# A change to a kernel

A Trainium2 kernel in Tile. Each change is traced through the code before it is run; then its result is given, and at the end why.

## The inputs

From the reference program:

~~~python
D_MODEL = 1024
BATCH = 1
SEQ = 512
DEPTH = 2
DEC_BATCH = 8
DEC_SEQ = 4
PAST_LEN = 4096
PAGE_SIZE = 128
N_MIXERS = 2
N_CONV_LAYERS = (DEPTH + 1) // 2
N_RET_LAYERS = DEPTH // 2
CONV_WIDTH = 3
N_HEADS = 4
QK_DIM = D_MODEL
HEAD_DK = QK_DIM // N_HEADS
V_DIM = 2 * D_MODEL
HEAD_DV = V_DIM // N_HEADS
RET_IN = 2 * QK_DIM + 2 * V_DIM
CHUNK = 128
D_FF = -(-8 * D_MODEL // (3 * 256)) * 256
RMS_EPS = 1e-6
GN_EPS = 1e-6
ROPE_BASE = 10000.0
kernel_name = "hybrid_shortconv_retention_decode_step"
_drawn_inputs = setup_inputs
def setup_inputs(seed: int = 0) -> dict:
    key = jax.random.key(seed)
    ks = jax.random.split(key, 16)
    nrm = jax.random.normal
    D = D_MODEL
    return {
        "x_prompt": nrm(ks[0], (BATCH, SEQ, D), jnp.float32),
        "x_sample": nrm(ks[1], (DEC_BATCH, DEC_SEQ, D), jnp.float32),
        "state_conv": nrm(ks[2], (N_CONV_LAYERS, DEC_BATCH, CONV_WIDTH - 1, D), jnp.float32),
        "state_ret": 0.5 * nrm(ks[3], (N_RET_LAYERS, DEC_BATCH, N_HEADS, HEAD_DK, HEAD_DV), jnp.float32),
        "norm_mix": 1.0 + 0.02 * nrm(ks[4], (DEPTH, D), jnp.float32),
        "norm_ffn": 1.0 + 0.02 * nrm(ks[5], (DEPTH, D), jnp.float32),
        "conv_w_in": nrm(ks[6], (N_CONV_LAYERS, D, 3 * D), jnp.float32) * D ** -0.5,
        "conv_w": nrm(ks[7], (N_CONV_LAYERS, CONV_WIDTH, D), jnp.float32) * CONV_WIDTH ** -0.5,
        "conv_w_out": nrm(ks[8], (N_CONV_LAYERS, D, D), jnp.float32) * D ** -0.5,
        "ret_w_in": nrm(ks[9], (N_RET_LAYERS, D, RET_IN), jnp.float32) * D ** -0.5,
        "ret_gn": 1.0 + 0.02 * nrm(ks[10], (N_RET_LAYERS, V_DIM), jnp.float32),
        "ret_w_out": nrm(ks[11], (N_RET_LAYERS, V_DIM, D), jnp.float32) * V_DIM ** -0.5,
        "ffn_w_gate": nrm(ks[12], (DEPTH, D, D_FF), jnp.float32) * D ** -0.5,
        "ffn_w_up": nrm(ks[13], (DEPTH, D, D_FF), jnp.float32) * D ** -0.5,
        "ffn_w_down": nrm(ks[14], (DEPTH, D_FF, D), jnp.float32) * D_FF ** -0.5,
        "final_norm": 1.0 + 0.02 * nrm(ks[15], (D,), jnp.float32),
    }
def setup_inputs(seed=0):
    import zlib
    import numpy as np
    out = dict(_drawn_inputs(seed))
    spreads = {}
    factors = {'norm_ffn': 3.157, 'ret_gn': 7.439, 'final_norm': 2.848}
    for name, (base, spread) in spreads.items():
        noise = np.random.default_rng([zlib.crc32(name.encode()), seed]).standard_normal(out[name].shape)
        drawn = base * np.exp(spread * noise) if base else spread * noise
        out[name] = __import__('jax').numpy.asarray(drawn.astype(out[name].dtype))
    for name, factor in factors.items():
        out[name] = (out[name] * factor).astype(out[name].dtype)
    return out
~~~

## The kernel

This version passes the check below. Parts that the changes do not touch are left out, as marked.

~~~python
from contextlib import ExitStack
import concourse.bass as bass
import concourse.tile as tile
from concourse import mybir
from concourse._compat import with_exitstack
F32 = mybir.dt.float32
F32R = mybir.dt.float32r
AF = mybir.ActivationFunctionType
ALU = mybir.AluOpType
P = 128
D = 1024
KT = D // P
SEQ = 512
NB = 8
DS = 4
NS = NB * DS
T = SEQ + NS
HT = T // 2
NH = 4
DV = 512
# ... lines 21 to 27 left out
NCONST = 512 + 32 + 2 * P + 4 * P + 2
NVEC = 80
NSLOT = NB * (2 + DS)
TS = NSLOT + SEQ
# ... lines 32 to 41 left out
def hybrid_decode_kernel(ctx: ExitStack, tc: tile.TileContext, a: dict, o: dict):
    nc = tc.nc
    const = ctx.enter_context(tc.tile_pool(name="const", bufs=1))
# ... lines 45 to 64 left out
    def each(fn, pt, *aps):
        if isinstance(pt, list):
            for hf in range(2):
                fn(pt[hf][:, :HT], *[ap[:, hf, :] for ap in aps])
        else:
            fn(pt[:, :, :HT], *aps)
    cb = const.tile([P, NCONST], F32, tag="cb", name="cb")
    mask_p = cb[:, 0:512]
    mask_s = cb[:, 512:544]
    ident = cb[:, 544 : 544 + P]
    mean_w = cb[:, 672 : 672 + P]
    mask_r = cb[:, 1312:1314]
# ... lines 77 to 96 left out
    R = resid.tile([P, 2, HT], F32, tag="R", name="R")
# ... lines 98 to 126 left out
    def project(pt, wh, wl, off, ah, al, first=True, last=True, ks=None, hfs=(0, 1), weave=iter(())):
        ks = list(ks or range(len(ah)))
        for k in ks:
            c = slice(off + k * P, off + (k + 1) * P)
            for i, (w, act) in enumerate(((wh, ah), (wh, al), (wl, ah))):
                for hf in hfs:
                    last_product[0] = nc.tensor.matmul(
                        half(pt, hf)[:, :HT],
                        w[:, c],
                        act[k][:, hf * HT : (hf + 1) * HT],
# ... lines 137 to 176 left out
    def rms_scale(sample=False, pt=None, rest=4):
# ... lines 178 to 195 left out
        for tt, hf, at, lo, hi in (
            (0, 0, 0, 0, P), (1, 0, P, 0, P), (2, 0, 2 * P, 0, HT - 2 * P),
            (2, 1, 0, HT - 2 * P, P), (3, 1, 3 * P - HT, 0, P), (4, 1, SEQ - HT, P - NS, P),
# ... lines 199 to 252 left out
        return {
            1: part(p1, 0), 2: part(p1, 1), 6: part(p2, 0), 5: part(p2, 1),
            7: part(p3, 0), 4: part(p3, 1), 3: part(p4, 0),
        }
    OPERAND = {1: 0, 5: 1, 2: 2, 3: 3, 7: 4, 6: 5, 4: 6}
    class Job:
        def __init__(self, srcs, operand, sw, take, sums=False):
            self.srcs, self.operand, self.sw, self.take, self.sums = srcs, operand, sw, take, sums
        order = (6, 5, 2)
        weave = iter(())
        def prepare(self, adding=False):
            self.w = weights7(*self.srcs, self.sw, adding, self.sums)
        def product(self, out, which, first):
            wh, wl = self.w[which]
            for k in range(KP):
                c = slice(k * P, (k + 1) * P)
                bh, bl = self.operand(k, which)
                for i, (w, b) in enumerate(((wh, bh), (wh, bl), (wl, bh))):
                    last = nc.tensor.matmul(
                        out, w[:, c], b,
                        start=(first and k == 0 and i == 0), stop=(k == KP - 1 and i == 2),
                        skip_group_check=True,
                    )
                if which not in (5, 6, 2):
                    with tc.issue_after(last.ins):
                        next(self.weave, None)
        def begin(self):
            self.a = bank()[:, :HT]
            self.product(self.a, 1, True)
            self.take("u1", self.a)
        def middle(self):
            for which in self.order:
                if which == 6:
                    self.product(self.a, 6, False)
                    self.take("u2", self.a)
                elif which == 5:
                    self.c = bank()[:, :HT]
                    self.product(self.c, 5, True)
                else:
                    self.b = bank()[:, :HT]
                    self.product(self.b, 2, True)
                    self.take("c11", self.b)
            self.product(self.a, 7, False)
            self.take("u3", self.a)
            self.take("c22", self.c)
        def end(self):
            self.product(self.a, 4, False)
            self.take("c21", self.a)
            self.product(self.c, 3, False)
            self.take("c12", self.c)
    def run(jobs, order, after, steps):
        jobs[0].order = order
        jobs[0].begin()
        jobs[0].weave = jobs[1].weave = steps
        for i, job in enumerate(jobs):
            nxt = jobs[i + 1] if i + 1 < len(jobs) else None
            if nxt is not None:
                nxt.prepare()
            job.middle()
            if nxt is not None:
                nxt.begin()
            job.end()
            after(i)
    last_snapshot = [None]
    def summed(dst, finish):
        def take(what, src):
            d = dst()
            at = {"1": d[:, 0, :HT], "2": d[:, 0, HT:], "3": d[:, 1, HT:]}
            if what[0] == "u":
                last_snapshot[0] = nc.scalar.activation(at[what[1]], src, AF.Copy)
            elif what != "c21":
                d = at[{"c11": "1", "c12": "2", "c22": "3"}[what]]
                nc.vector.tensor_add(d, d, src)
            finish(what, src)
        return take
    wide("mmss")
    with ExitStack() as c0:
        low = c0.enter_context(tc.tile_pool(name="cv0", bufs=1, reuse_waits="tile"))
        sw = c0.enter_context(tc.tile_pool(name="cvs", bufs=1, reuse_waits="tile"))
        tp = c0.enter_context(tc.tile_pool(name="cv", bufs=4, reuse_waits="tile"))
# ... lines 333 to 338 stand in the diff
            parts = [slice(0, P), slice(P, KP * P), slice(KP * P, KT * P)]
            nc.sync.dma_start(x[0], a["xT"][0])
            nc.scalar.dma_start(vec, a["vec"])
            pieces[0][2](parts[0])
            pieces[1][2](parts[0], nc.scalar)
            queued = last_load[0]
            pieces[2][2](parts[0])
            with tc.issue_after(queued.ins):
                nc.scalar.activation(R[:, 0, 0:1], ones[:, 0:1], AF.Silu)
            wm = bank()
            for _ in range(WARM):
                nc.tensor.matmul(wm[:, :P], ones, ones, start=True, stop=True)
            steps = [lambda c=slice(hf * HT, (hf + 1) * HT): split_x(0, g_mix(0, 0), c) for hf in range(2)]
            steps[1:1] = [lambda: pieces[0][3](parts[0])]
            steps += [lambda p=p: p[3](parts[0]) for p in pieces[1:]]
            for kt in range(1, KT):
                steps.append(lambda kt=kt: split_x(kt, g_mix(0, kt)))
                nc.sync.dma_start(x[kt], a["xT"][kt])
                if kt in (1, 3):
                    for p in pieces:
                        p[2](parts[1 + kt // 3])
                        steps.append(lambda p=p, kt=kt: p[3](parts[1 + kt // 3]))
            last = steps[0]()
# ... lines 362 to 368 stand in the diff
            pts = [psum() for _ in range(3)]
            for kt in range(KT):
                for p, pt in zip(pieces, pts):
                    project(pt, p[0], p[1], 0, xh, xl, kt == 0, kt == KT - 1, ks=[kt])
            return pts
        def products(f, js, weave=iter(())):
            pts = []
            for j in js:
                wh, wl = load_piece(a["cvin"][3 * f + j], KT * P)
                pt = psum()
                project(pt, wh, wl, 0, xh, xl, weave=weave)
                pts.append(pt)
            return pts
        sums = {}
        def operand_sums(k):
            f = fs[k]
            for j in range(2):
                kt = k + j * KP
                nc.scalar.activation(f[:, 2 * j : 2 * j + 2, :], halves(x[kt]), AF.Copy, scale=g_mix(0, kt))
            b11, b12, b21, b22 = [f[:, j, :] for j in range(4)]
            nc.vector.tensor_sub(b11, b12, b11)
            nc.vector.tensor_sub(b12, b22, b12)
            nc.vector.tensor_sub(b22, b22, b11)
            nc.vector.tensor_sub(b21, b21, b22)
            sums[k] = [one.tile([P, 4, HT], F32R, tag=f"{t}{k}", name=nm(t)) for t in ("oh", "ol")]
            split(*sums[k], f)
        def operand(k, which):
            if which in (1, 2, 3):
                kt, c = k + (KP if which > 1 else 0), slice(HT, T) if which == 3 else slice(0, HT)
                return xh[kt][:, c], xl[kt][:, c]
            return [t[:, {5: 0, 7: 1, 4: 2, 6: 3}[which], :] for t in sums[k]]
        def temp(tag, n=T):
            return tp.tile([P, 2 * TS], F32, tag="t", name=nm(tag))[:, : 2 * n].rearrange("p (a b) -> p a b", a=2)
        def slots(t):
            return t[..., :NSLOT].rearrange("p a (b s) -> p a b s", s=6)
        def tokens(t):
            return t[:, :, SEQ:].rearrange("p a (b s) -> p a b s", s=DS)
# ... lines 406 to 415 stand in the diff
                for j in (1, 2):
                    nc.vector.scalar_tensor_tensor(
                        y[:, i, :], u[:, i, j : j + TS], w_cv(j, f + i), y[:, i, :], op0=ALU.mult, op1=ALU.add
                    )
            if scaled:
                r = R.rearrange("p a b -> p (a b)").unsqueeze(1).to_broadcast([P, 2, T])
                nc.vector.tensor_mul(y[:, :, NSLOT:], y[:, :, NSLOT:], r[:, :, :SEQ])
                nc.vector.tensor_mul(slots(y)[..., :DS], slots(y)[..., :DS], tokens(r))
            return y
        def mixed_in(b, y, f):
            nc.vector.tensor_mul(b[:, :, :SEQ], b[:, :, :SEQ], y[:, :, NSLOT:])
            nc.vector.tensor_mul(tokens(b), tokens(b), slots(y)[..., :DS])
            yhh = low.tile([P, 2, T], F32R, tag=f"y{f // 2}", name=nm("yh"))
            split(yhh, yll[:, f : f + 2, :], b)
            yh.extend(yhh[:, i, :] for i in range(2))
        yh = []
        yll = high.tile([P, KT, T], F32R, tag="yl", name="yl")
        yl = [yll[:, k, :] for k in range(KT)]
        c, b = temp("c"), temp("b")
        u = signal()
        edges(u, 0)
        steps = rms_scale()
        pts = [start()]
        for d, pt in zip((b, c), pts[0]):
            each(lambda p, di: nc.scalar.activation(di, p, AF.Copy), pt, halves(d[:, 0, :]))
        pts.append(products(1, range(3), steps))
        with ExitStack() as order:
            for last in (last_x[0], last_x[1], last_square[0]):
                order.enter_context(tc.issue_after(last.ins))
            for k in range(KP):
                operand_sums(k)
        nc.vector.tensor_mul(R2, R, R)
        for d, r, j in ((c, R2, 1), (b, R, 0)):
            nc.vector.tensor_mul(halves(d[:, 0, :]), halves(d[:, 0, :]), r)
            each(lambda p, di, ri: nc.vector.tensor_mul(di, p, ri), pts[1][j], halves(d[:, 1, :]), r)
        for i in range(2):
            ph = pts[i][2]
            nc.vector.tensor_mul(u[:, i, NSLOT + 2 : NSLOT + 2 + HT], half(ph, 0)[:, :HT], c[:, i, :HT])
            nc.vector.tensor_mul(u[:, i, NSLOT + 2 + HT :], half(ph, 1)[:, : SEQ - HT], c[:, i, HT:SEQ])
            nc.vector.tensor_mul(
                slots(u)[:, i, :, 2:], half(ph, 1)[:, SEQ - HT : HT].rearrange("p (b s) -> p b s", s=DS),
                tokens(c)[:, i],
            )
        c2, pair = temp("c"), {}
        for i in range(2):
            (pt,) = products(2 + i, [1])
            each(lambda p, di, ri: nc.vector.tensor_mul(di, p, ri), pt, halves(c2[:, i, :]), R2)
        def job(f, j):
            def take(what, src):
                if what == "c21":
                    nc.scalar.activation(pair[j][:, 1, :HT], src, AF.Copy)
                elif what == "c12" and j == 1:
                    r = sqlast.unsqueeze(1).to_broadcast([P, 2, T])
                    nc.vector.tensor_mul(pair[1], pair[1], r)
                elif what == "c12" and j == 2:
                    u = signal()
                    edges(u, f)
                    nc.vector.tensor_mul(u[:, :, NSLOT + 2 :], pair[1][:, :, :SEQ], pair[2][:, :, :SEQ])
                    nc.vector.tensor_mul(slots(u)[..., 2:], tokens(pair[1]), tokens(pair[2]))
                    pair["y"] = taps(u, f)
                elif what == "c12":
                    mixed_in(pair[0], pair["y"], f)
            def dst(fresh=[True]):
                if fresh[0]:
                    fresh[0] = False
                    pair[j] = temp("bch"[j])
                return pair[j]
            return Job([a["cvin"][3 * (f + i) + j] for i in range(2)], operand, sw, summed(dst, take), True)
        pair[1] = c2
        jobs = [job(f, j) for f in range(2, KT, 2) for j in (1, 2, 0) if f > 2 or j != 1]
        jobs[0].prepare()
# ... lines 487 to 492 stand in the diff
            project(early[-1][2], *early[-1][:2], 0, yh, yl, last=False, ks=range(KT - 2))
        for i, n in enumerate(PAIRED[0]):
            if i < 2:
                wh, wl, pt = early[i]
                project(pt, wh, wl, 0, yh, yl, first=False, ks=(KT - 2, KT - 1))
            else:
                wh, wl = load_piece(a["cvout"][n], KT * P)
                pt = psum()
                project(pt, wh, wl, 0, yh, yl)
            residual(n, pt)
    def ffn(layer, next_gain, then=None):
        with ExitStack() as c1:
            tp = c1.enter_context(tc.tile_pool(name=f"ff{layer}", bufs=4, reuse_waits="tile"))
            sw = c1.enter_context(tc.tile_pool(name=f"sw{layer}", bufs=1, reuse_waits="tile"))
            fp = c1.enter_context(tc.tile_pool(name=f"ffp{layer}", bufs=2, reuse_waits="tile"))
            one = c1.enter_context(tc.tile_pool(name=f"ffo{layer}", bufs=1, reuse_waits="tile"))
            lp = c1.enter_context(tc.tile_pool(name=f"ffl{layer}", bufs=1, reuse_waits="tile"))
            def operand_tiles(i, blocks):
                pool = lp if i == KP - 1 else one
                return [pool.tile([P, blocks, HT], F32R, tag=f"{t}{i}", name=nm(t)) for t in ("oh", "ol")]
            oh, ol = zip(*[operand_tiles(i, 7) for i in range(KP)])
            def hidden(m):
                if m == HJ - 1:
                    return [[t[0][:, 2 * i : 2 * i + 2, :].rearrange("p a b -> p (a b)") for i in range(2)] for t in (oh, ol)]
                s = m % KP
                return (xh[s], xh[s + KP]), (xl[s], xl[s + KP])
            def tail(m, g, u):
                hs, ls = hidden(m)
                for i in range(2):
                    split(hs[i], ls[i], u[:, i, :])
            blocks = {}
            def operand(kt):
                k = kt % KP
                if kt < KP:
                    blocks[k] = fp.tile([P, 5, HT], F32, tag="f", name=nm("f"))
                f = blocks[k]
                where = f[:, 0:5:4, :] if kt < KP else f[:, 2:4, :]
                nc.scalar.activation(where, halves(x[kt]), AF.Copy, scale=g_ffn(layer, kt))
                return (operands_left if kt < KP else operands_rest)(f, oh[k], ol[k])
            def gate_up(m):
                made = {}
                def tile2(tag):
                    if tag not in made:
                        made[tag] = tp.tile([P, 2, T], F32, tag="gu", name=nm(tag))
                    return made[tag]
                def gate(what, src):
                    g = tile2("g")
                    r = R.rearrange("p a b -> p (a b)").unsqueeze(1).to_broadcast([P, 2, T])
                    if what == "c21":
                        nc.scalar.activation(g[:, 1, :HT], src, AF.Copy)
                    elif what == "c12":
                        nc.vector.tensor_mul(g, g, r)
                        nc.scalar.activation(g, g, AF.Silu)
                        nc.vector.tensor_mul(g, g, r)
                def up(what, src):
                    g, u = tile2("g"), tile2("u")
                    if what == "c21":
                        nc.vector.tensor_mul(u[:, 1, :HT], src, g[:, 1, :HT])
                    elif what == "c22":
                        nc.vector.tensor_mul(u[:, 1, HT:], u[:, 1, HT:], g[:, 1, HT:])
                    elif what == "c12":
                        nc.vector.tensor_mul(u[:, 0, :], u[:, 0, :], g[:, 0, :])
                        tail(m, g, u)
                return [
                    Job(
                        [a["ffgu"][layer, 2 * j + q] for j in (m, m + HJ)],
                        lambda k, which: [t[k][:, OPERAND[which], :] for t in (oh, ol)], sw,
                        summed(lambda tag="gu"[q]: tile2(tag), (gate, up)[q]),
                    )
                    for q in range(2)
                ]
            def group_acts(ms):
                hl = [hidden(m) for m in ms]
                return [h[i] for i in range(2) for h, _ in hl], [l[i] for i in range(2) for _, l in hl]
            def group_weights(n, ms, spare=False):
                c = slice(ms[0] * P, (ms[-1] + 1) * P)
                w = wts.tile([P, 2, len(ms) * P], F32, tag="w", name=nm("w"))
                for i in range(2):
                    last_load[0] = nc.sync.dma_start(w[:, i, :], a["ffdn"][layer, i * KT + n][:, c])
                wh, wl = parts2(2 * len(ms) * P, *((fp, ("f", "f")) if spare else ()))
# ... lines 573 to 620 left out
            last = groups[-1]
            late = LATE if layer == 1 else 0
            wide("mms" if late else "smm")
            down(last, made_in[: KT - late])
            if layer == 1:
                final(last, group_acts(last), group_weights, fp, tp)
            if then is not None:
                then(tp, fp, sw, operand_tiles)
    def final(ms, acts, group_weights, fp, tp):
        ah, al = acts
        ws = [group_weights(n, ms) for n in range(KT - LATE, KT)]
        sums = {}
        def products(hf):
            c = slice(hf * HT, (hf + 1) * HT)
            for n in range(KT - LATE, KT):
                wh, wl = ws[n - KT + LATE]
                pt = [None, None]
                pt[hf] = bank()
                project(pt, wh, wl, 0, ah, al, hfs=(hf,))
                nc.vector.tensor_add(x[n][:, c], x[n][:, c], half(pt, hf)[:, :HT])
                square_sum(n, tp, "gu", 4, c=c, add=nc.vector)
                yield
        def gained(hf):
            c = slice(hf * HT, (hf + 1) * HT)
            y = [fp.tile([P, 4, HT], F32, tag="f", name=nm("ya")), tp.tile([P, 4, HT], F32, tag="gu", name=nm("yb"))]
            for kt in range(KT):
                with tc.issue_after(last_square[0].ins) if hf and kt == KT - 2 else ExitStack():
                    nc.scalar.activation(y[kt // 4][:, kt % 4, :], x[kt][:, c], AF.Copy, scale=g_fin(kt))
            return y
        def scale(hf):
            pt = bank()
            mq = pt[:, 496:499]
            for i, at in enumerate((0, P, HT - P)):
                cols = slice(hf * HT + at, hf * HT + at + P)
                last_sum[hf] = nc.tensor.matmul(mq[:, i : i + 1], sqacc[:, cols], mean_w[:, 0:1], start=True, stop=True)
            nc.vector.tensor_scalar_add(rN[:, :3], mq, EPS)
            nc.gpsimd.tensor_tensor(rN[:, :3], rN[:, :3], expo[:, :3], op=ALU.pow)
            yield
            for i, (lo, hi) in enumerate(((0, P), (0, P), (3 * P - HT, P))):
                last_spread[0] = spread(pt[:, i * P : i * P + hi - lo], i, lo, hi)
            sums[hf] = pt[:, :HT]
        def out(hf, y, w):
            yy = y[w // 2][:, w % 2 * 2 : w % 2 * 2 + 2, :]
            if w == 0:
                with tc.issue_after(last_square[0].ins):
                    nc.scalar.activation(R[:, hf, :], sums[hf], AF.Copy)
                for i in range(2):
                    nc.gpsimd.tensor_tensor(yy[:, i, :], yy[:, i, :], R[:, hf, :], op=ALU.mult)
            else:
                nc.vector.tensor_mul(yy, yy, sums[hf].unsqueeze(1).to_broadcast([P, 2, HT]))
            q = nc.sync if w % 2 else nc.scalar
            q.dma_start(o["yT"][hf][:, 2 * w : 2 * w + 2], yy)
        last_sum, last_spread = {}, [None]
        def idle(n, ins):
            with tc.issue_after(ins):
                wm = bank()
                for _ in range(n):
                    last_spread[0] = nc.tensor.matmul(wm[:, :P], ones, ones, start=True, stop=True)
        drain(products(0))
        first, second = scale(0), products(1)
        next(second)
        next(first)
        y0 = gained(0)
        drain(second)
        drain(first)
        out(0, y0, 0)
        out(0, y0, 1)
        idle(4, last_spread[0].ins)
        rest = scale(1)
        with tc.issue_after(last_spread[0].ins):
            next(rest)
        idle(5, last_sum[1].ins)
        y1 = gained(1)
        out(0, y0, 2)
        out(0, y0, 3)
        drain(rest)
        for w in range(4):
            out(1, y1, w)
    dram = ctx.enter_context(tc.tile_pool(name="dram", bufs=1, space=bass.MemoryType.DRAM))
    qk_made = [dram.tile([P, 2, T], F32, tag=f"qk{w}", name=nm("qkm")) for w in range(2)]
# ... lines 701 to 706 stand in the diff
        for part in (MADE[:KP], MADE[KP:]):
            for (wh, wl), pt in zip(ws, pts):
                first = part[0] == MADE[0]
                project(pt, wh, wl, 0, xh, xl, first, not first, ks=part, weave=iter(()) if first else steps)
        qs = []
        for dt in range(2):
            qw = load_piece(a["rtqk"][0, dt], KT * P, adding=True)
            qs.append(psum() if dt else [bank(), bank()])
            project(qs[dt], *qw, 0, xh, xl, weave=steps)
        drain(steps)
        made = [tp.tile([P, 2, T], F32, tag="gu", name=nm("qk")) for _ in range(2)]
        for which, two in ((1, pts), (0, qs)):
            for dt, pt in enumerate(two):
                each(lambda p, d: nc.scalar.activation(d, p, AF.Copy), pt, halves(made[which][:, dt, :]))
            nc.scalar.dma_start(qk_made[which], made[which])
        sums = {}
        for i, k in enumerate(MADE[::2]):
            f = fp.tile([P, 4, HT], F32, tag="f", name=nm("f"))
            with ExitStack() as order:
                for last in last_x:
                    order.enter_context(tc.issue_after(last.ins))
                for j in range(2):
                    kt = k + j * KP
                    nc.scalar.activation(f[:, 2 * j : 2 * j + 2, :], halves(x[kt]), AF.Copy, scale=g_mix(1, kt))
                b11, b12, b21, b22 = [f[:, j, :] for j in range(4)]
                nc.vector.tensor_sub(b11, b12, b11)
            nc.vector.tensor_sub(b12, b22, b12)
            nc.vector.tensor_sub(b22, b22, b11)
            nc.vector.tensor_sub(b21, b21, b22)
            sums[k] = operand_tiles((i + 1) % KP, 4)
            split(*sums[k], f)
        def operand(k, which):
            if which in (1, 2, 3):
                kt, c = k + (KP if which > 1 else 0), slice(HT, T) if which == 3 else slice(0, HT)
                return xh[kt][:, c], xl[kt][:, c]
            return [t[:, {5: 0, 7: 1, 4: 2, 6: 3}[which], :] for t in sums[k]]
        def gates(h, n):
            made = {}
            def tile2():
                if not made:
                    made[0] = tp.tile([P, 2, T], F32, tag="gu", name=nm("gate"))
                return made[0]
            def gate(what, src):
                g = tile2()
                if what == "c21":
                    nc.scalar.activation(g[:, 1, :HT], src, AF.Copy)
                elif what == "c12":
                    r = R.rearrange("p a b -> p (a b)").unsqueeze(1).to_broadcast([P, 2, T])
                    nc.vector.tensor_mul(g, g, r)
                    nc.scalar.activation(g, g, AF.Silu)
                    for i in range(2):
                        nc.scalar.activation(g[:, i, :], g[:, i, :], AF.Copy, scale=g_ret(h * 4 + n + i))
                    nc.scalar.dma_start(gate_made[h][:, n : n + 2, :], g)
            return Job([a["rtg"][h, n + i] for i in range(2)], operand, sw, summed(tile2, gate))
        jobs = [gates(h, n) for h in AHEAD for n in (0, 2)]
        jobs[0].prepare()
        run(jobs, (2, 5, 6), lambda i: None, iter(()))
    ffn(0, lambda kt: g_mix(1, kt), ahead)
    with ExitStack() as c2:
        wide("m")
        vp = c2.enter_context(tc.tile_pool(name="rtv", bufs=1, reuse_waits="tile"))
        qp = c2.enter_context(tc.tile_pool(name="rtq", bufs=1, reuse_waits="tile"))
        kp = c2.enter_context(tc.tile_pool(name="rtk", bufs=1, reuse_waits="tile"))
        tp = c2.enter_context(tc.tile_pool(name="rt", bufs=2, reuse_waits="tile"))
        one = c2.enter_context(tc.tile_pool(name="rt1", bufs=1, reuse_waits="tile"))
        sp = c2.enter_context(tc.tile_pool(name="st", bufs=3, reuse_waits="tile"))
        qm = one.tile([P, 2, 4, 2, 8], F32, tag="qm", name="qm")
        scp = one.tile([P, P], F32R, tag="scp", name="scp")
        nc.gpsimd.memset(scp.bitcast(F32), 0.0)
        nc.gpsimd.memset(qm, 0.0)
        places = one.tile([NS, 4, P], F32R, tag="places", name="places")
        with tc.issue_after(last_residual[0].ins):
            nc.vector.tensor_copy(places, cb[:NS, 800 : 800 + 4 * P].rearrange("p (w c) -> p w c", w=4))
        sum4 = one.tile([P, NS], F32R, tag="sum4", name="sum4")
        part4 = one.tile([P, 2, NS], F32, tag="part4", name="part4")
        for i in range(2):
            nc.vector.tensor_add(
                part4[:, i, :], ident[:, 2 * i * NS : (2 * i + 1) * NS], ident[:, (2 * i + 1) * NS : (2 * i + 2) * NS]
            )
        nc.vector.tensor_add(sum4, part4[:, 0, :], part4[:, 1, :])
# ... lines 787 to 809 left out
        def qk_loaded(st):
# ... lines 811 to 813 left out
            for which in (1, 0):
# ... lines 815 to 817 left out
                if which:
                    for hf in range(2):
                        c = slice(hf * HT, (hf + 1) * HT)
                        t = kp.tile([P, 2, HT], F32, tag="rt0", name=nm("rt0"), bufs=1)
# ... lines 822 to 827 left out
        def qk_project(h, st, which, dt, inside=None):
# ... lines 829 to 861 left out
        def value(h, st):
# ... lines 863 to 865 left out
            for c in range(4):
                wh, wl = load_piece(a["rtv"][h, c], 2 * DV, keep=raw)
                for k2 in range(2):
                    kt = 2 * c + k2
                    cw = slice(k2 * DV, (k2 + 1) * DV)
# ... lines 871 to 875 left out
                if c % 2:
                    with tc.issue_after(last.ins):
                        for g in range(4):
                            kt = 2 * c - 2 + g
                            nc.tensor.matmul(
                                pvs[g * NS : (g + 1) * NS, 0, :], xs[:, kt, :],
                                raw[kt // 2][:, kt % 2 * DV : (kt % 2 + 1) * DV],
# ... lines 883 to 897 left out
            v4 = tp.tile([P, 2, DV], F32R, tag="mid", name=nm("v4"), bufs=1)
# ... lines 899 to 904 left out
            v2 = [pool.tile([NS, DV], F32R, tag=f"rt{i}", name=nm("v2"), bufs=1) for i, pool in enumerate((kp, tp))]
            split(*v2, pvs[:NS, 1, :])
            vh = vp.tile([P, 4, DV], F32R, tag="vyh", name=nm("vh"), bufs=1)
            vl = swapped(h == 1, [P, 4, DV], F32R, "vl")
# ... lines 909 to 933 left out
        def state(h, st, c):
            knh, knl, k2 = st["kn"]
            vh, vl, v2 = st["v"]
            if c == 0:
                st["state"] = [bank(), bank()]
                st["mid"] = [
                    tp.tile([P, 2, DV], F32R, tag=t, name=nm("mid"), bufs=1) for t in ("rot0", "mid")
# ... lines 941 to 948 left out
            for dt, pt in enumerate(st["state"]):
                if c == 0:
                    split(st["mid"][0][:, dt, :], st["mid"][1][:, dt, :], pt)
                else:
                    so = tp.tile([P, DV], F32, tag="yn", name=nm("so"), bufs=2)
                    nc.scalar.activation(so, pt, AF.Copy)
                    nc.sync.dma_start(o["retp"][h, dt], so)
        def sample_operands(h, st):
# ... lines 957 to 960 left out
            vs = qp.tile([P, DV], F32R, tag="vs", name=nm("vs"), bufs=1)
# ... lines 962 to 968 left out
        def gate_project(h, st, n):
            if n == 0:
                st["gate"] = []
            if h == NH - 1 and n % 2 == 0:
# ... lines 973 to 984 left out
        def scores(h, st, c):
# ... lines 986 to 990 left out
            cs = slice(c * 256, (c + 1) * 256)
            for i in range(2):
                js = token_tiles(2 * c + i)
                for dt in range(2):
                    mm3(
                        pt[:, i * 256 : (i + 1) * 256], kh[:, dt, js], kl[:, dt, js],
                        qh[:, dt, cs], ql[:, dt, cs], dt == 0, dt == 1,
                    )
            sf = kp.tile([P, 384], F32, tag="rt0", name=nm("sf"), bufs=1)
            nc.vector.tensor_mul(sf[:, :256], pt[:, :256], mask_p[:, :256])
            nc.vector.tensor_mul(sf[:, 256:], pt[:, 384:], mask_p[:, :P])
            split(st["sh"][:, c, :], st["sl"][:, c, :], sf)
        def normalized(src, tag="yn"):
# ... lines 1004 to 1009 left out
            yn = tp.tile([P, DV], F32, tag=tag, name=nm("yn"), bufs=2 if tag == "yn" else 1)
# ... lines 1011 to 1027 left out
        def gated(h, st, yn, it, pt=None):
# ... lines 1029 to 1058 left out
        rets_in = a["rets"].rearrange("(g r) h d p v -> r h d p g v", r=2)
        rets_out = o["rets"].rearrange("(g r) h d p v -> r h d p g v", r=2)
        def states_load(h, st, i):
            r, dt = RD[i]
            S = st["S"][i] = sp.tile([P, 4, DV], F32, tag="S", name=nm("S"))
# ... lines 1064 to 1130 left out
        st = qk_start(0)
        qk_loaded(st)
        older = None
        for h in range(NH):
            more = h + 1 < NH
# ... lines 1136 to 1192 left out
                held_project(h, 2, single=True)
            yn3 = normalized(p3)
            if not more:
                held_project(h, 3)
            gated_pair(h, st, (yns, 4), (yn3, 3))
            if more:
                qk_project(h + 1, nxt, 0, 0)
                qk_project(h + 1, nxt, 0, 1)
            if not more:
                held_project(h, 0, False, single=True)
                held_project(h, 1, False)
                last_project(h, st)
            older, st = st, nxt
    ffn(1, None)
def _tables(np):
    half = P
    inv = np.power(np.float32(10000.0), -np.arange(half, dtype=np.float32) / np.float32(half)).astype(np.float32)
    pos = np.concatenate([np.arange(SEQ), np.tile(PAST + np.arange(DS), NB)]).astype(np.float32)
    ang = (inv[:, None] * pos[None, :]).astype(np.float32).astype(np.float64)
    rope = np.stack([np.cos(ang), np.sin(ang)]).astype(np.float32)
    tp, ts = np.arange(SEQ), np.tile(np.arange(DS), NB)
    gtab = np.zeros((NH, 2, T))
    for h in range(NH):
        g = _gamma(h)
        gtab[h, 0] = np.concatenate([g ** (tp - (SEQ - 1.0)), g ** (ts - (DS - 1.0))])
        gtab[h, 1] = np.concatenate([g ** (SEQ - 1.0 - tp), g ** (DS - 1.0 - ts)]) / 16.0
    gtab = np.ascontiguousarray(np.broadcast_to(gtab[:, None], (NH, P, 2, T))).astype(np.float32)
    cb = np.zeros((P, NCONST), np.float32)
    j = np.arange(P)
    cb[:, 0:512] = np.arange(512)[None, :] >= j[:, None]
    n = np.arange(NS)
    cb[:NS, 512:544] = (n[:, None] // DS == n[None] // DS) & (n[:, None] <= n[None])
    cb[:, 544 : 544 + P] = np.eye(P)
    cb[:, 672 : 672 + P] = 1.0 / D
    here = (n[:, None] // 8 == j[None] // 32) & (n[:, None] % 8 == j[None] % 8)
    place = (j[None] % 32) // 8
    for w, at in enumerate(((0, 2), (1,), (0, 1), (2,))):
        cb[:NS, 800 + w * P : 800 + (w + 1) * P] = here & np.isin(place, at)
    for r in range(2):
        cb[:, 1312 + r] = (j % 8) // 4 == r
    return rope, gtab, cb
def kernel(**inputs):
    import numpy as np
    import concourse.bacc as _bacc
    import concourse.tile as _tile
    from concourse import mybir as _mybir
    from concourse.bass_utils import run_bass_kernel_spmd as _run
    w = {k: np.asarray(v) for k, v in inputs.items()}
    def pieces(m, kt):
        k, n = m.shape
        return m.reshape(kt, P, n // P, P).transpose(2, 1, 0, 3).reshape(n // P, P, kt * P)
    def tiles(v):
        return v.reshape(-1, P).T
    xs = np.concatenate([w["x_prompt"].reshape(SEQ, D), w["x_sample"].reshape(NS, D)])
    rope, gtab, cb = _tables(np)
    cvin = pieces(w["conv_w_in"][0], KT).reshape(3, KT, P, D).transpose(1, 0, 2, 3).reshape(3 * KT, P, D)
    gu = np.stack(
        [
            np.stack([pieces(w["ffn_w_gate"][l], KT), pieces(w["ffn_w_up"][l], KT)], axis=1).reshape(2 * FJ, P, D)
            for l in range(2)
        ]
    )
    dn = np.stack(
        [
            np.concatenate([pieces(w["ffn_w_down"][l][s * HJ * P : (s + 1) * HJ * P], HJ) for s in range(2)])
            for l in range(2)
        ]
    )
    rin = w["ret_w_in"][0]
    q = pieces(rin[:, 0:1024], KT).reshape(NH, 2, P, D)
    k = pieces(rin[:, 1024:2048], KT).reshape(NH, 2, P, D)
    rtv = rin[:, 2048:4096].reshape(4, 2, P, NH, DV).transpose(3, 0, 2, 1, 4).reshape(NH, 4, P, 2 * DV)
    rtg = pieces(rin[:, 4096:6144], KT).reshape(NH, 4, P, D)
    rout = np.stack(
        [pieces(w["ret_w_out"][0][h * DV : (h + 1) * DV], 4) for h in range(NH)]
    ).reshape(NH, 4, 2, P, 512).transpose(0, 1, 3, 2, 4).reshape(NH, 4, P, 1024)
    vec = np.concatenate(
        [
            tiles(w["norm_mix"]), tiles(w["norm_ffn"]), tiles(w["conv_w"][0]), tiles(w["ret_gn"][0]),
            tiles(w["final_norm"]),
# ... lines 1273 to 1280 stand in the diff
        "cvout": pieces(w["conv_w_out"][0], KT), "ffgu": gu, "ffdn": dn, "rope": rope, "gtab": gtab,
# ... lines 1282 to 1288 stand in the diff
    arrays, a, o = {}, {}, {}
    for name, v in ins.items():
        v = np.ascontiguousarray(v)
        arrays[f"in_{name}_dram"] = v
        a[name] = nc.dram_tensor(f"in_{name}_dram", v.shape, f32, kind="ExternalInput").ap()
    for name, shape in outs.items():
        o[name] = nc.dram_tensor(f"out_{name}_dram", shape, f32, kind="ExternalOutput").ap()
    with _tile.TileContext(nc) as tc:
        hybrid_decode_kernel(tc, a, o)
# ... lines 1298 to 1312 stand in the diff
~~~

## The check

Each version is built for the chip and then run in the instruction-level simulator with its race detector on. The run must end, and the outputs must be finite and agree with the reference within bounds. A version can fail by a data race, a semaphore race, a deadlock, NaN or inf, wrong values, a read of memory that it has not written, or a refusal by the build. The simulator fills memory that was never written with NaN and refuses most reads of bytes that still belong to an earlier tile. Tile gives a tile its slot at its first write; tiles of one tag take their slots in the order in which the code first writes them, while other ready work may be reordered; a deadlock over slots is found when the kernel is built.

## Change 1, to the kernel above

~~~diff
--- before.py
+++ after.py
@@ -333,6 +333,8 @@
         one = c0.enter_context(tc.tile_pool(name="cv1", bufs=1, reuse_waits="tile"))
         high = c0.enter_context(tc.tile_pool(name="cv2", bufs=1, side="right", reuse_waits="tile"))
         R2 = halves(sqlast)
+        st = mask_p[:, : KT * NB * 2].rearrange("p (k b s) -> p k b s", k=KT, b=NB)
+        cs = mask_p[:, P : P + KT * 18].rearrange("p (k n) -> p k n", k=KT)
         fs = [low.tile([P, 4, HT], F32, tag=f"y{i}", name=nm("f")) for i in range(KP)]
         def start():
             pieces = [load_piece(a["cvin"][j], KT * P, parts=True) for j in range(3)]
@@ -362,7 +364,8 @@
             for step in steps[1:]:
                 with tc.issue_after(last.ins):
                     last = step()
-            nc.sync.dma_start(cb, a["cb"])
+            nc.sync.dma_start(cb[:, 512:], a["cb"][:, 512:])
+            nc.sync.dma_start(st, a["st"])
             with tc.issue_after(last.ins):
                 for kt in range(KT):
                     square_sum(kt, None, add=nc.vector)
@@ -406,10 +409,13 @@
         def signal():
             return one.tile([P, 2, 2 + TS], F32, tag="u", name=nm("u"))
         def edges(u, f):
-            nc.gpsimd.dma_start(u[:, :, : NSLOT + 2], a["st"][:, f : f + 2, :])
+            nc.gpsimd.memset(u[:, :, NSLOT : NSLOT + 2], 0.0)
+            nc.gpsimd.tensor_copy(slots(u)[..., :2], st[:, f : f + 2])
         def taps(u, f, scaled=True):
-            nc.gpsimd.dma_start(o["conv"][:, f : f + 2, :NSLOT], u[:, :, :NSLOT])
-            nc.gpsimd.dma_start(o["conv"][:, f : f + 2, NSLOT:], u[:, :, TS:])
+            nc.gpsimd.tensor_copy(cs[:, f : f + 2, :2], u[:, :, TS:])
+            nc.gpsimd.tensor_copy(
+                cs[:, f : f + 2, 2:].rearrange("p a (b s) -> p a b s", s=2), slots(u)[..., DS:]
+            )
             y = temp("y", TS)
             for i in range(2):
                 nc.scalar.activation(y[:, i, :], u[:, i, :TS], AF.Copy, scale=w_cv(0, f + i))
@@ -487,6 +493,7 @@
         mixed_in(b, taps(u, 0, False), 0)
         run(jobs, (2, 5, 6), lambda i: None, iter(()))
         wide("m")
+        nc.gpsimd.dma_start(o["conv"], cs)
         early = []
         for n in PAIRED[0][:2]:
             early.append((*load_piece(a["cvout"][n], KT * P), psum()))
@@ -701,6 +708,7 @@
     gate_made = {h: dram.tile([P, 4, T], F32, tag=f"g{h}", name=nm("gm")) for h in AHEAD}
     def ahead(tp, fp, sw, operand_tiles):
         wide("m")
+        nc.sync.dma_start(mask_p, a["cb"][:, :512])
         steps = rms_scale(True, [bank(), bank()])
         ws = [load_piece(a["rtqk"][0, 2 + dt], KT * P) for dt in range(2)]
         pts = [psum() for _ in ws]
@@ -1273,8 +1281,7 @@
         ],
         axis=1,
     )
-    st = np.zeros((P, KT, NSLOT + 2), np.float32)
-    st[:, :, :NSLOT].reshape(P, KT, NB, 2 + DS)[..., :2] = w["state_conv"][0].reshape(NB, 2, KT, P).transpose(3, 2, 0, 1)
+    st = w["state_conv"][0].reshape(NB, 2, KT, P).transpose(3, 2, 0, 1)
     rets = w["state_ret"][0].reshape(NB, NH, 2, P, DV)
     ins = {
         "xT": xs.T.reshape(KT, P, T), "vec": vec, "cb": cb, "st": st, "cvin": cvin,
@@ -1282,7 +1289,7 @@
         "rtqk": np.concatenate([q, k], axis=1), "rtv": rtv, "rtg": rtg, "rtout": rout, "rets": rets,
     }
     outs = {
-        "yT": (2, P, KT, HT), "conv": (P, KT, NSLOT + 2), "retp": (NH, 2, P, DV), "rets": (NB, NH, 2, P, DV),
+        "yT": (2, P, KT, HT), "conv": (P, KT, 18), "retp": (NH, 2, P, DV), "rets": (NB, NH, 2, P, DV),
     }
     nc = _bacc.Bacc("TRN2", target_bir_lowering=False, num_devices=1)
     f32 = _mybir.dt.float32
@@ -1298,15 +1305,14 @@
     r = _run(nc, [arrays], core_ids=[0])
     got = {name: r.results[0][f"out_{name}_dram"] for name in outs}
     y = got["yT"].transpose(0, 3, 2, 1).reshape(T, D)
-    conv = got["conv"].transpose(2, 1, 0).reshape(NSLOT + 2, D)
-    conv_s = conv[:NSLOT].reshape(NB, 2 + DS, D)[:, DS:]
+    conv = got["conv"].transpose(2, 1, 0).reshape(18, D)
     retp = got["retp"].reshape(1, 1, NH, 256, DV)
     rets_o = got["rets"].reshape(1, NB, NH, 256, DV)
     return (
         np.ascontiguousarray(y[:SEQ]).reshape(1, SEQ, D),
         np.ascontiguousarray(y[SEQ:]).reshape(NB, DS, D),
-        np.ascontiguousarray(conv[NSLOT:]).reshape(1, 1, 2, D),
-        np.ascontiguousarray(conv_s).reshape(1, NB, 2, D),
+        np.ascontiguousarray(conv[:2]).reshape(1, 1, 2, D),
+        np.ascontiguousarray(conv[2:]).reshape(1, NB, 2, D),
         np.ascontiguousarray(retp),
         np.ascontiguousarray(rets_o),
     )
~~~

### Trace

1. The diff, hunk by hunk.
 - `st` and `cs` become views of `mask_p`, that is of `cb[:, 0:512]` in the `const` pool. There is no new tile or tag.
 - In `start()`, the load of all of `cb` becomes a load of `cb[:, 512:]` plus a DMA of `a["st"]` into `st`, both on the sync queue.
 - `edges` drops its DMA into `u` for a GpSimd memset of two columns and a GpSimd copy from `st`.
 - `taps` drops two output DMAs for two GpSimd copies into `cs`.
 - After `run(...)` and `wide("m")`, one DMA sends `cs` to `o["conv"]`.
 - `ahead` loads `mask_p` from `a["cb"][:, :512]`.
 - On the host, `st` loses its padding, `conv` shrinks to 18 columns, and the unpacking follows.

2. Sizes of the views. `KT * NB * 2` = 8*8*2 = 128, so `st` covers columns 0 to 127 as [128, 8, 8, 2]. `cs` starts at 128 and takes 8*18 = 144 columns, ending at 272. The two are disjoint and lie below 512, where `mask_s` begins. `cb[:, 512:]` touches neither.

3. Host shapes. `reshape(NB, 2, KT, P).transpose(3, 2, 0, 1)` gives (128, 8, 8, 2), the shape of `st`. `o["conv"]` is (P, 8, 18), the shape of `cs`. The output becomes (18, D) by `transpose(2, 1, 0)`. Rows 0 and 1 are the prompt pair, and rows 2 to 17 reshape to (8, 2, D). The layout agrees.

4. Is all of `u` still written? NSLOT = 48, TS = 560, and `u` has 562 columns for each of two blocks. The memset covers 48 and 49. The copy covers offsets 0 and 1 of each six-column slot: for b = 0 columns 0, 1; for b = 3 columns 18, 19; for b = 7 columns 42, 43. The products write `slots(u)[..., 2:]`, offsets 2 to 5, and `u[:, :, 50:]`, 512 columns. For f = 0 these are split as 50 to 321 (HT = 272) and 322 to 561 (SEQ - HT = 240). Every column has a writer, so dropping the zeros of the old DMA leaves no hole.

5. Are the copies in `taps` the same data? `u[:, :, TS:]` is columns 560 and 561, two wide, into `cs[:, f : f + 2, :2]`. `slots(u)[..., DS:]` is offsets 4 and 5, shape [P, 2, 8, 2], and the destination's 16 columns split to 8 by 2. The old host code also took `[:, DS:]`. For f = 0 the source and destination have equal shapes, and likewise for 2, 4 and 6.

6. Legality of the new operands. All are fp32 in SBUF, with at most three free dimensions. The Trainium skill's GPSIMD reference lists `memset` and `tensor_copy` on that engine; PSUM is not involved. Its warning about Q7 cores concerns partitions written by a different core. Here each copy keeps partition p on partition p, so core k reads only what core k holds.

7. Who writes `st` before its first read? The only write is `nc.sync.dma_start(st, a["st"])`, in the body of `start()`. The readers are the calls of `edges`. For f = 2, 4 and 6 these sit inside `take`, run by `run(jobs, ...)`, which comes well after `start()` has been called.

8. The call for f = 0 is different. The printed order is:
 `u = signal()`
 `edges(u, 0)`
 `steps = rms_scale()`
 `pts = [start()]`
 So `edges(u, 0)` emits `nc.gpsimd.tensor_copy(slots(u)[..., :2], st[:, 0:2])` before the call of `start()` emits any load. Does `def start()` standing higher in the file help? No: a definition emits nothing, and its body runs at `pts = [start()]`.

9. Could an earlier instruction have filled columns 0 to 31 of `cb`, which `st[:, 0:2]` covers (2*8*2 = 32)? The former load of `cb` was also inside `start()`, and the diff splits it there. The other new load of `mask_p` is in `ahead`, called from `ffn(0, ...)`, later still. The setup lines between the views and `wide("mmss")` are partly left out. The passing code needed no write of the mask there, and no diff hunk adds one.

10. Could the dependency tracking put the DMA first? Dependencies follow the order in which the code writes accesses. With the copy before the DMA in that order, the pair is a read followed by a write, so the DMA waits for the copy. No edge makes the copy wait for the DMA. The old `edges` read `a["st"]` straight from DRAM, an external input, so its early place was harmless; the new one reads an SBUF view.

11. What the read meets. `cb` has had no write at that point, so the tile has not even received a slot by a first write. The source is memory never written, on all 128 partitions, 32 columns each. If it were let through, NaN would enter `slots(u)` offsets 0 and 1, and then the taps through `u[:, i, :TS]`, so sample outputs would be NaN.

12. The remaining places. `cs` is filled for f = 0, 2, 4, 6 before the `o["conv"]` DMA, since the last `taps` lies inside `run`. The reload of `mask_p` in `ahead` overlaps the `cs` read, and that write-after-read pair is tracked on the `cb` tile. The reader `scores` multiplies by `mask_p` in the later retention block, after `ffn(0, ..., ahead)`, so the mask is in place in the printed lines.

13. Weighing. Shapes, layout, engine legality, output gathering and mask restoration close. One fault remains and does not depend on scheduling: the first `edges(u, 0)` reads `st` ahead of its only load. It should be met first as a read of unwritten memory, with NaN in the outputs as the less likely label.

Verdict before the run: it reads memory that it has not written, or goes out of bounds (chance of passing: 4 in 100).

### Result

The version read memory that it had not written, or went out of bounds.

~~~text
RuntimeError: Attempt to read data for sbuf tensor cb_67 (id: 6) accessed memory that's uninitialized
~~~

## Trying a fix

Steps 8 to 11 found this fault. The message's tensor `cb_67` is the `cb` tile behind `st`; `edges(u, 0)` reads its columns 0 to 31 before `pts = [start()]` emits the only load. The repair must put that call after the load; the later `edges(u, f)` calls already follow it.

~~~diff
--- before.py
+++ after.py
@@ -440,7 +440,7 @@
         c, b = temp("c"), temp("b")
         u = signal()
-        edges(u, 0)
         steps = rms_scale()
         pts = [start()]
+        edges(u, 0)
         for d, pt in zip((b, c), pts[0]):
             each(lambda p, di: nc.scalar.activation(di, p, AF.Copy), pt, halves(d[:, 0, :]))
~~~

The DMA into `st` now precedes the copy in code order, so the copy waits for it, and `taps(u, 0, False)` still comes later. The first write of `u` moves behind those in `start()`, which could change slot placement or expose an ordering problem in a full memory. The tile, its tag and its size are unchanged, and the first products into `u` still come after. A fault in the shared mask columns could also have been hidden, but steps 2 and 12 find none in the printed lines. Chance of passing: 88 in 100.

The patched version passed the check.

The pass confirms that tracing the copy after the load removes the refused read, and that nothing behind it fails the check; the patched version was not run on a chip. The patch cures the order and keeps every part of the change. It gives up the early fill of the columns of `u` that come from `st`: their copy now waits for the load, while the memset of columns 48 and 49 does not need it. The printed lines show no other place to mend.

## Why change 1 failed

Tile takes dependencies from the order in which accesses are traced, so a read traced before the only load gets no wait on it. The rule that decides the case comes from the message: a `tensor_copy`'s read of bytes that nothing has written is refused. Before the change, the DMA in `edges` read `a["st"]`, an external input that is filled before the kernel starts, so the early call was harmless.

A chip would be harmed too (not run): by the code, the copy takes whatever lies in that SBUF, and the sample taps use it.

The trace in hindsight. The forecast was right: neither the later first write of `u` nor the shared mask columns brought a failure. Step 8 decided the case, and step 10 adds that tracking cannot reverse the pair. Step 7's "only write" holds for the name `st`; step 9 adds the later `mask_p` load over the same bytes. Steps 9 and 11 rest partly on left-out setup lines when they treat `cb` as unwritten; the message settles that for the bytes read. The passing run supports steps 4, 5 and 12 on the filling of `u`, the output layout and the mask reload. The NaN of step 11 stays not run.

To carry over. When a read of a DRAM input is replaced by a read of an SBUF copy of it, check that every caller is traced after the load, at the place where the function holding the load is called rather than where it is defined.
